# A change to a kernel

A Trainium2 kernel in raw Bass. Each change is traced through the code before it is run; then its result is given, and at the end why.

## The inputs

From the reference program:

~~~python
D_MODEL = 1024
BATCH = 1
SEQ = 1024
DEPTH = 1
MIX_WIDTH = D_MODEL
HEAD_DIM = 64
ATTN_WIDTH = MIX_WIDTH // 2
N_Q_HEADS = ATTN_WIDTH // HEAD_DIM
N_KV_HEADS = 2
KV_WIDTH = N_KV_HEADS * HEAD_DIM
TOK_WIDTH = MIX_WIDTH - ATTN_WIDTH
N_TOK_HEADS = TOK_WIDTH // HEAD_DIM
N_IN = ATTN_WIDTH + 2 * KV_WIDTH + 2 * TOK_WIDTH
CHUNK = 128
Q_BLOCK = 128
GRID_W = 64
ROPE_THETA = 10000.0
D_FF = 2816
CONV_W = 3
N_MOD = 6
EPS = 1e-6
SSM_D_INNER = D_MODEL
SSM_HEAD_DIM = 64
SSM_HEADS = SSM_D_INNER // SSM_HEAD_DIM
SSM_GROUPS = 4
SSM_STATE = 128
SSM_CONV = 4
SSM_CHUNK = 128
SSM_CONV_DIM = SSM_D_INNER + 2 * SSM_GROUPS * SSM_STATE
ATT_D = D_MODEL
ATT_HEAD_DIM = 64
ATT_HEADS = ATT_D // ATT_HEAD_DIM
ATT_BLOCK = 128
RMS_EPS = 1e-6
IN_SPLITS = (SSM_D_INNER, SSM_CONV_DIM, SSM_HEADS, ATT_D, ATT_D, ATT_D, ATT_HEADS, ATT_D, D_MODEL, D_MODEL)
IN_COLS = SSM_D_INNER + SSM_CONV_DIM + SSM_HEADS + 4 * ATT_D + ATT_HEADS + 2 * D_MODEL
_drawn_inputs = setup_inputs
def setup_inputs(seed=0):
    out = dict(first_inputs(seed))
    for name, value in second_inputs(seed + 1).items():
        if name != "x":
            out[name + "_2"] = value
    return out
def setup_inputs(seed=0):
    import zlib
    import numpy as np
    out = dict(_drawn_inputs(seed))
    spreads = {}
    factors = {'b_ada': 2.739,
     'g_norm1': 3.273,
     'g_q': 8.0,
     'g_k': 8.0,
     'g_tok_v': 6.277,
     'b_s': 8.0,
     'g_attn_out': 3.711,
     'g_tok_out': 4.104,
     'g_norm2': 3.174,
     'b_conv': 8.0,
     'conv_b_2': 2.815}
    for name, (base, spread) in spreads.items():
        noise = np.random.default_rng([zlib.crc32(name.encode()), seed]).standard_normal(out[name].shape)
        drawn = base * np.exp(spread * noise) if base else spread * noise
        out[name] = __import__('jax').numpy.asarray(drawn.astype(out[name].dtype))
    for name, factor in factors.items():
        out[name] = (out[name] * factor).astype(out[name].dtype)
    return out
~~~

## The kernel

This version passes the check below. Parts that the changes do not touch are left out, as marked.

~~~python
from contextlib import ExitStack
import numpy as np
import concourse.bass as bass
from concourse import mybir
F32 = mybir.dt.float32
F32R = mybir.dt.float32r
ACT = mybir.ActivationFunctionType
ALU = mybir.AluOpType
AX = mybir.AxisListType.X
T = 1024
KT = 8
NFF = 22
# ... lines 13 to 15 left out
HALF = (slice(0, 512), slice(512, 1024))
# ... lines 17 to 74 left out
class Kernel:
    def __init__(self, nc, ctx, d):
# ... lines 77 to 79 left out
        def at(name, cols, dt, off):
            return nc.alloc_sbuf_tensor_at(name, [128, cols], dt, offset=base + off)
# ... lines 82 to 86 left out
        self.wf = at("wf", 24 * 1024, F32, 100 * kb)
        m = [196 * kb]
        def small(name, cols, dt=F32):
            t = at(name, cols, dt, m[0])
# ... lines 91 to 97 stand in the diff
        self.st = small("st", 64)
        self.idr = small("idr", 128, F32R)
        self.maskr = small("maskr", 128, F32R)
        self.rcol = small("rcol", 4)
        self.end = small("end", 128)
# ... lines 103 to 110 stand in the diff
        self.endv = self.end[:, :].rearrange("p (c h) -> p c h", h=16)
        self.tm = v3(self.w(23))
        self.xdt, self.xde, self.prev = (v3(self.w(i, 2), 256) for i in (6, 8, 10))
        self.ps = [nc.alloc_psum_tensor("ps%d" % i, [128, 1024], F32) for i in range(4)]
# ... lines 115 to 129 left out
    def at(self, *label):
        return self.known[label] if label in self.known else (None, 0)
    def w(self, i, n=1):
        return self.wf[:, i * 1024:(i + n) * 1024]
# ... lines 134 to 146 left out
    def small(self, key, cols):
        if key not in self.sm_of:
            self.sm_of[key] = sum(n for _, n in self.sm_of.values()), cols
        o, n = self.sm_of[key]
        assert o + n <= 256
        return self.sm[:, o:o + n]
    def bank(self, b):
        return self.ps[b // 2][:, (b % 2) * 512:(b % 2 + 1) * 512]
class Seven:
    def __init__(self, K, name, x, last, pairs, sums, sixth, mixed, highs, fourth=None):
        self.K, self.name, self.x, self.pairs = K, name, x, pairs
        self.sums, self.sixth, self.mixed_in, self.highs = sums, sixth, mixed, highs
# ... lines 159 to 206 left out
        K, t = self.K, {1: 2, 2: 3, 3: 1, 5: 4}.get(k)
# ... lines 208 to 232 left out
    def bank(self, i, k):
        return 4 + (7 * i + k) % 4
# ... lines 235 to 240 left out
class Engine:
    def __init__(self, K, name, op):
        self.K, self.name, self.op = K, name, op
# ... lines 244 to 251 left out
    def wait_ge(self, sem, n):
        if sem is not None and self.reached.get(sem.name, 0) < n:
            self.reached[sem.name] = n
            self.op.wait_ge(sem, n)
    def counts(self, sem_name, by, label):
        K = self.K
        K.value[sem_name] = K.value.get(sem_name, 0) + by
# ... lines 259 to 261 left out
    def done(self, *label):
        return self.counts(self.name + "_done", 1, label)
    def lands(self, sem_name, *label):
        return self.counts(sem_name, 16, label)
# ... lines 266 to 269 left out
        self.K.known[label] = self.K.sem(n), self.K.value.get(n, 0)
# ... lines 271 to 314 left out
    def tail(self, gen, *steps):
        next(gen)
        self.tails.append((gen, [self.clock + n for n in steps]))
# ... lines 318 to 334 left out
    a = r[:, 0:2048]
    return v3(a, 256), v3(r[:, 2048:4096], 256), v3(a.bitcast(F32), 256)
YT = (18, 19, 20, 21, 16, 17, 12, 13)
TOK_TMP = ((12, 11), (10, 19))
# ... lines 339 to 347 stand in the diff
def after_fillers(e, gen):
    while e.fillers:
        e.fill(1)
        yield
    yield from gen
# ... lines 353 to 361 left out
def steps(n):
    for _ in range(n):
        yield
class TensorEngine(Engine):
# ... lines 366 to 368 left out
    def bank_free(self, b):
        for label in self.emptied[b]:
            self.wait_ge(*self.K.at(*label))
    def empties(self, pair, *labels):
        self.emptied[2 * pair] = self.emptied[2 * pair + 1] = labels
    def consts(self):
        self.wait_ge(*self.K.at("const"))
    def modulation(self, i, m, n):
        K, a = self.K, self.K.htf[:, i * 1024:(i + 1) * 1024]
        self.consts()
# ... lines 379 to 387 left out
    def modulation_columns(self, m):
        K, row = self.K, self.K.w(ROWS[m])
        self.wait_ge(*K.at("row_copy", m))
        for j in range(2):
            t = self.op.matmul(K.bank(6 + m)[:, j:j + 1], row[0:1, j * 128:(j + 1) * 128],
                               K.c_one[0:1, 0:1], start=True, stop=True)
        t.then_inc(*self.done("column", m))
        self.emptied[6 + m] = (("mod", m),)
    def dense(self, key, pair, x, kt=KT, n0=0, nk=None, halves=(0, 1), bank=None, at=None,
              name=None):
        K = self.K
# ... lines 399 to 402 left out
        for h in halves:
# ... lines 404 to 406 left out
            for j in range(kt):
# ... lines 408 to 411 left out
                if j == 0:
                    self.bank_free(b)
# ... lines 414 to 448 left out
        K = self.K
        return lambda j, h: (K.hth(j), K.htl(j), (("hi", name, j, h), ("lo", name, j, h)))
    def sums(self, *args):
        self.run(self.sums_by_steps(*args))
    def sums_by_steps(self, tiles, after, ncol, pair, key, bank=0):
        K = self.K
        rhs = K.c_one[:, 0:1] if ncol == 1 else K.cst[:, 256:384:64]
        self.consts()
        for label in after:
            self.wait_ge(*K.at(*label))
        self.bank_free(2 * pair + bank)
        for c in range(8):
            o = 512 * bank + c * ncol
            for n, i in enumerate(tiles):
                t = self.op.matmul(K.ps[pair][:, o:o + ncol], K.w(i)[:, c * 128:(c + 1) * 128], rhs,
                                   start=(n == 0), stop=(n == len(tiles) - 1))
            if c == 7:
                t.then_inc(*self.done("sums", key))
                self.emptied[2 * pair + bank] = (("sqrt", key),)
            if c % 2:
                yield
    def spread(self, tmp, pair, key, taken):
        K = self.K
        for h in (0, 1):
            self.consts()
            self.wait_ge(*K.at("copied", key))
            self.bank_free(2 * pair + h)
            for c in range(4 * h, 4 * h + 4):
                t = self.op.transpose(K.ps[pair][:, c * 128:(c + 1) * 128],
                                      K.w(tmp)[:, c * 128:(c + 1) * 128], K.c_id)
            t.then_inc(*self.done("spread", key, h))
        self.empties(pair, *taken)
    def to_tokens(self, i, after, pair, key):
        K = self.K
        for h in (0, 1):
            self.consts()
            for label in after:
                self.wait_ge(*K.at(*label))
            self.bank_free(2 * pair + h)
            for c in range(4 * h, 4 * h + 4):
                t = self.op.transpose(K.ps[pair][:, c * 128:(c + 1) * 128],
                                      K.w(i)[:, c * 128:(c + 1) * 128], K.c_id)
            t.then_inc(*self.done("turned", key, h))
    def norm1(self):
        self.block()
        self.sums([8], [("xsq", 7)], 1, 2, "norm1")
# ... lines 495 to 500 left out
        self.load_to(18)
        self.ahead(self.K.tiles[0] - 1)
    def project1(self):
        K = self.K
# ... lines 505 to 523 stand in the diff
            self.empties(p % 2, ("vcopy",))
            yield
            self.to_tokens(18 + 2 * (p % 2), [("vcopy",)], 2, "v1")
            self.empties(2, ("vstack", 1))
            yield
        def u_tail(p, m):
            self.empties(3 if p == 13 else p % 2, ("u", m))
            yield
        def z_tail(p, m):
            y_i, s_i = 18 + 2 * (p % 2), 19 + 2 * (p % 2)
            y = K.w(y_i)
            self.empties(p % 2, ("zgelu", m))
            yield
            self.sums([s_i], [("zsquare", m)], 2, 2, ("in", 10 + m))
# ... lines 538 to 541 left out
            self.empties(3, ("ztokens", m))
# ... lines 543 to 545 left out
            for c in range(8):
                self.bank_free(4 + c // 4)
# ... lines 548 to 555 left out
            self.empties(2, ("zbias", m))
            yield
        def tail_of(p, n):
            if n < 5:
                return qk_tail(p, n)
            if n == 5:
                return v_tail(p, n)
            return u_tail(p, n - 6) if n < 10 else z_tail(p, n - 10)
        self.two(("in", 0), 0, ("in", 1), 1, x)
        for p, n in enumerate(ORDER):
            if p >= 2:
                at = self.fetch(("in", n), 1), self.block_of_key, self.next_tile - 1
                until = K.tiles[self.next_tile + 1]
                for c, _ in enumerate(self.dense(("in", n), 3 if p == 13 else p % 2, x, at=at)):
                    self.tick()
                    if c % 4 == 2 and self.next_block <= until:
# ... lines 572 to 578 stand in the diff
        K = self.K
        nk = (qt + 1) * 128 if causal else 1024
        pair = g % 2
        qs = K.wrr(q)[:, qt * 128:(qt + 1) * 128]
        for half in range((nk + 511) // 512):
# ... lines 584 to 586 left out
            self.bank_free(2 * pair + half)
# ... lines 588 to 591 left out
            if diag:
                self.consts()
# ... lines 594 to 600 left out
    def turn(self, A, g, qt, p, causal):
        K = self.K
        nk = qt + 1 if causal else 8
        par = g % 2 if nk <= 4 else 0
        self.consts()
        for half in range((nk + 3) // 4):
# ... lines 607 to 609 left out
            self.bank_free(4 + bk)
            for j in js:
                o = bk * 512 + (j - js[0]) * 128
                t = self.op.transpose(K.ps[2][:, o:o + 128], K.w(p)[:, j * 128:(j + 1) * 128],
                                      K.c_id)
            t.then_inc(*self.done("turn", A, g, half))
            self.emptied[4 + bk] = (("phi", A, g, half), ("plo", A, g, half))
    def back(self, A, g, qt, hi, lo, v, causal, ready):
        K = self.K
# ... lines 619 to 625 left out
        self.bank_free(6)
# ... lines 627 to 635 left out
        K = self.K
# ... lines 637 to 657 left out
        K = self.K
# ... lines 659 to 687 left out
    def ffn_sums(self, h):
        K = self.K
# ... lines 690 to 695 left out
        t.then_inc(*self.done("sums", "ffn", h))
        self.emptied[4 + h] = (("sqrt", "ffn", h),)
    def ffn_spread(self, h):
        K = self.K
# ... lines 700 to 707 left out
        K = self.K
# ... lines 709 to 733 left out
        K = self.K
# ... lines 735 to 751 left out
        K = self.K
# ... lines 753 to 765 left out
        K = self.K
# ... lines 767 to 775 left out
        K = self.K
# ... lines 777 to 836 left out
        at = {}
# ... lines 838 to 853 left out
        K = self.K
# ... lines 855 to 877 left out
        K = self.K
# ... lines 879 to 970 left out
        K = self.K
# ... lines 972 to 1041 left out
        K = self.K
# ... lines 1043 to 1067 left out
    def final_sums(self, h):
        K = self.K
# ... lines 1070 to 1078 left out
        t.then_inc(*self.done("sums", "final", h))
        self.emptied[0] = (("sqrt", "final", h),)
    def final_spread(self, h):
        K = self.K
# ... lines 1083 to 1102 left out
class ScalarEngine(Engine):
# ... lines 1104 to 1109 left out
        K = self.K
# ... lines 1111 to 1121 left out
        K = self.K
# ... lines 1123 to 1142 left out
    def sqrt(self, pair, ncol, scale, eps, key, bank=0):
        K = self.K
        r = K.small(key, 8 * ncol)
        self.wait_ge(*K.at("ones"))
        self.wait_ge(*K.at("sums", key))
# ... lines 1148 to 1153 left out
        K = self.K
# ... lines 1155 to 1164 left out
        K = self.K
# ... lines 1166 to 1174 left out
        K = self.K
# ... lines 1176 to 1180 left out
    def start(self):
        K = self.K
        self.wait_ge(*K.at("const"))
        self.op.activation(K.csilu, K.p("c", 0, 8), ACT.Silu).then_inc(*self.done("csilu"))
        self.op.activation(K.idr[:, :], K.c_id, ACT.Copy).then_inc(*self.done())
        self.op.activation(K.maskr[:, :], K.c_mask, ACT.Copy, scale=-NEG,
                           bias=NEG).then_inc(*self.done("maskr"))
    def norm1(self):
        K, w = self.K, self.K.w
        for j in range(8):
            self.wait_ge(*K.at("xT", j))
            if j == 0:
                self.op.activation(w(8), w(0), ACT.Square).then_inc(*self.done("xsq1", 0))
            else:
                if j > 2:
                    self.wait_ge(*K.at("xsq", j - 2))
                self.op.activation(w(9 + j % 2), w(j), ACT.Square).then_inc(*self.done("xsq1", j))
# ... lines 1198 to 1218 left out
        K = self.K
# ... lines 1220 to 1230 left out
        K = self.K
        ps = v3(K.ps[pair][:, :])
# ... lines 1233 to 1236 left out
    def project1(self):
        K, w = self.K, self.K.w
        self.attention = self.attend1()
        def qk_tail(p, n):
            y, s = w(18 + 2 * (p % 2)), w(19 + 2 * (p % 2))
            self.full("in", n)
            self.wait_ge(*K.at("lo", "norm1", 7, 1))
# ... lines 1244 to 1253 stand in the diff
            self.wait_ge(*K.at("normed", n))
            if n < 4:
                self.stack_high(y, (2 * n, 2 * n + 1), ("q", n))
            else:
# ... lines 1258 to 1268 left out
        def z_tail(p, m):
# ... lines 1270 to 1282 left out
            self.op.activation(s, y, ACT.Square).then_inc(*self.done("zsquare", m))
# ... lines 1284 to 1302 left out
        def tail_of(p, n):
            if n < 5:
                return qk_tail(p, n)
            if n == 5:
                return v_tail(p, n)
            return u_tail(p, n - 6) if n < 10 else z_tail(p, n - 10)
# ... lines 1309 to 1323 left out
        K = self.K
# ... lines 1325 to 1342 left out
        K = self.K
# ... lines 1344 to 1356 left out
        K = self.K
# ... lines 1358 to 1362 left out
    def attend1(self):
        K, w = self.K, self.K.w
        for s in range(-2, 66):
# ... lines 1366 to 1376 left out
            if s in (4, 8, 12, 16):
# ... lines 1378 to 1380 left out
                if j == 0:
                    self.op.activation(w(22), w(14), ACT.Square).then_inc(*self.done("toksq1", 0))
                else:
                    if j > 1:
                        self.wait_ge(*K.at("toksq", j - 1))
                    self.op.activation(w(23), w(14 + j),
                                       ACT.Square).then_inc(*self.done("toksq1", j))
            if s == 22:
                self.sqrt(3, 1, 1.0 / 512, K.eps, "tok", 1)
            if s in (36, 43, 50):
# ... lines 1391 to 1393 left out
                if j == 0:
                    self.op.activation(w(8), K.htlf(4),
                                       ACT.Square).then_inc(*self.done("attsq1", 0))
                else:
                    if j > 1:
                        self.wait_ge(*K.at("attsq", j - 1))
                    self.op.activation(w(9), K.htlf(4 + j),
                                       ACT.Square).then_inc(*self.done("attsq1", j))
            yield
    def att_square(self, c, part, last):
        K, w = self.K, self.K.w
# ... lines 1405 to 1409 left out
        K = self.K
# ... lines 1411 to 1414 left out
        K, w = self.K, self.K.w
# ... lines 1416 to 1441 left out
    def out_squares(self, h, n):
        K, w, c = self.K, self.K.w, HALF[h]
# ... lines 1444 to 1451 left out
        self.op.activation(w(20 + n % 2 if n else 22)[:, c], w(n)[:, c],
                           ACT.Square).then_inc(*self.done("x1sq1", h, n))
    def ffn_factor(self, h):
        K = self.K
        r = K.small(("ffn", h), 4)
        self.wait_ge(*K.at("sums", "ffn", h))
# ... lines 1458 to 1460 left out
        K, c = self.K, HALF[h]
# ... lines 1462 to 1466 left out
        K, w = self.K, self.K.w
# ... lines 1468 to 1531 left out
        K = self.K
# ... lines 1533 to 1537 left out
    def squares(self, h, n):
        K, w = self.K, self.K.w
# ... lines 1540 to 1546 left out
        self.op.activation(w(8 + n % 3 if n else 22)[:, c], w(n)[:, c],
                           ACT.Square).then_inc(*self.done("x2sq1", h, n))
    def norm_half(self, h):
        K, w = self.K, self.K.w
# ... lines 1551 to 1560 left out
        K = self.K
# ... lines 1562 to 1565 left out
        K = self.K
# ... lines 1567 to 1597 left out
        K, w = self.K, self.K.w
# ... lines 1599 to 1664 left out
    def ssm(self):
        K, w = self.K, self.K.w
# ... lines 1667 to 1694 left out
        def decay_from(g, q):
# ... lines 1696 to 1702 left out
            self.op.activation(e_t[a, :], x[a, :], ACT.Exp).then_inc(*self.done("from", g, q))
# ... lines 1704 to 1707 left out
        def norm(g):
            for pr in (0, 1):
# ... lines 1710 to 1713 left out
                self.op.activation(w((4, 5)[pr]), w(15 + pr),
                                   ACT.Square).then_inc(*self.done("ysq", g, pr))
# ... lines 1716 to 1763 left out
        K, w = self.K, self.K.w
# ... lines 1765 to 1865 left out
    def last(self):
        K, w = self.K, self.K.w
# ... lines 1868 to 1882 left out
        for h in (0, 1):
            c = HALF[h]
            for n in range(8):
# ... lines 1886 to 1894 left out
                self.op.activation(w(20 + n % 2 if n else 22)[:, c], bank,
                                   ACT.Square).then_inc(*self.done("osq", h, n))
# ... lines 1897 to 1904 left out
    def final_factor(self, h):
        K = self.K
        r = K.small(("final", h), 4)
        self.wait_ge(*K.at("sums", "final", h))
# ... lines 1909 to 1911 left out
        K = self.K
# ... lines 1913 to 1928 left out
class VectorEngine(Engine):
# ... lines 1930 to 1932 left out
        K = self.K
# ... lines 1934 to 1939 left out
        K = self.K
# ... lines 1941 to 1977 left out
        K = self.K
# ... lines 1979 to 1982 left out
        K = self.K
# ... lines 1984 to 1995 left out
        K = self.K
# ... lines 1997 to 2003 left out
        K = self.K
# ... lines 2005 to 2011 left out
        K = self.K
# ... lines 2013 to 2023 left out
        K = self.K
        ps = v3(K.ps[pair][:, :])
# ... lines 2026 to 2033 left out
        K, w = self.K, self.K.w
# ... lines 2035 to 2080 left out
            low(j, 1)
            if j < 4:
                y(j + 4, 1)
    def project1(self):
        K, w = self.K, self.K.w
# ... lines 2086 to 2092 stand in the diff
                self.wait_ge(*K.at("spread", ("in", n - 1), 1))
# ... lines 2094 to 2100 stand in the diff
            self.op.tensor_tensor(y, y, s, ALU.add).then_inc(*self.done("rot", n))
            self.wait_ge(*K.at("rot", n))
            self.wait_ge(*K.at("spread", ("in", n), 1))
            self.op.tensor_tensor(y, y, K.ps[2][:, :], ALU.mult).then_inc(*self.done("normed", n))
# ... lines 2105 to 2114 left out
        def z_tail(p, m):
# ... lines 2116 to 2119 left out
            self.wait_ge(*K.at("sums", ("in", n)))
# ... lines 2121 to 2143 left out
        def tail_of(p, n):
            if n < 5:
                return qk_tail(p, n)
            if n == 5:
                return v_tail(p, n)
            return u_tail(p, n - 6) if n < 10 else z_tail(p, n - 10)
        self.fetch(("in", 0), 1)
        self.fetch(("in", 1), 1)
        for p, n in enumerate(ORDER):
# ... lines 2153 to 2161 left out
            self.tail(tail_of(p, n), *tail_steps(p))
        self.last_tails()
    def top(self, A, g, h, qt, p, causal):
        K = self.K
        nk = (qt + 1) * 128 if causal else 1024
        m = K.st[:, 4 * (g % 16):4 * (g % 16) + 1]
        ps = K.ps[g % 2][:, 0:nk]
# ... lines 2169 to 2183 left out
        K = self.K
# ... lines 2185 to 2190 left out
        K = self.K
# ... lines 2192 to 2205 left out
        K = self.K
# ... lines 2207 to 2212 left out
        K = self.K
# ... lines 2214 to 2234 left out
        K, w = self.K, self.K.w
# ... lines 2236 to 2244 left out
        K, w = self.K, self.K.w
# ... lines 2246 to 2254 left out
        K, w = self.K, self.K.w
# ... lines 2256 to 2299 left out
        K, w, c = self.K, self.K.w, HALF[h]
# ... lines 2301 to 2313 left out
        K = self.K
# ... lines 2315 to 2321 left out
        K, w, c = self.K, self.K.w, HALF[h]
# ... lines 2323 to 2333 left out
        K, w, c = self.K, self.K.w, HALF[h]
# ... lines 2335 to 2339 left out
        K, w = self.K, self.K.w
# ... lines 2341 to 2408 left out
        K, w, st = self.K, self.K.w, self.K.up
# ... lines 2410 to 2435 left out
        K = self.K
# ... lines 2437 to 2443 left out
        K, w = self.K, self.K.w
# ... lines 2445 to 2469 left out
        K, w = self.K, self.K.w
# ... lines 2471 to 2488 left out
        K, w = self.K, self.K.w
# ... lines 2490 to 2498 left out
        K = self.K
        self.low(K.w(j), K.hth(j), K.htl(j), h, "ssm", j, h)
    def down(self):
        K = self.K
# ... lines 2503 to 2524 left out
    def gates(self):
        K, w = self.K, self.K.w
        st = K.gate
        def sums():
            for t, i, j, ready in ((1, 3, 1, ()), (3, 0, 3, (1,)), (2, 0, 1, (3, 1)), (4, 4, 2, (2,))):
                for m in (0, 1):
                    for n in range(8):
                        self.wait_ge(*K.at("lo", "ssm", n, 1))
                    for r in ready:
                        self.wait_ge(*K.at("t", "gate", r, 2 * m))
                    x = (st.value(i, m) if i else
                         v3(w(4 + 2 * m, 2), 1024)[:, :, HALF[1]])
                    self.op.tensor_tensor(st.value(t, m), x, st.value(j, m),
                                          ALU.subtract).then_inc(*self.done("t", "gate", t, 2 * m))
                    self.mark("t", "gate", t, 2 * m + 1)
# ... lines 2540 to 2601 left out
    def ssm(self):
        K, w = self.K, self.K.w
# ... lines 2604 to 2624 left out
        def decay(g, q):
# ... lines 2626 to 2628 left out
            self.wait_ge(*K.at("from", g, q))
# ... lines 2630 to 2634 left out
        def norm(g):
# ... lines 2636 to 2648 left out
            self.wait_ge(*K.at("sums", ("ssm", g)))
# ... lines 2650 to 2672 left out
        for g in range(4):
# ... lines 2674 to 2726 left out
            for pr in (0, 1):
# ... lines 2728 to 2731 left out
                self.wait_ge(*K.at("from", g, 2 * pr))
                self.wait_ge(*K.at("from", g, 2 * pr + 1))
# ... lines 2734 to 2752 left out
        K, w = self.K, self.K.w
# ... lines 2754 to 2819 left out
        K, w = self.K, self.K.w
# ... lines 2821 to 2875 left out
        K = self.K
# ... lines 2877 to 2884 left out
        K, w, c = self.K, self.K.w, HALF[h]
# ... lines 2886 to 2890 left out
        K, w, c = self.K, self.K.w, HALF[h]
# ... lines 2892 to 2907 left out
class GpSimd(Engine):
# ... lines 2909 to 2911 left out
        K = self.K
# ... lines 2913 to 2938 left out
        K = self.K
# ... lines 2940 to 2947 left out
    def project1(self):
        K, w = self.K, self.K.w
        self.attention = self.attend1()
        def qk_tail(p, n):
            y = w(18 + 2 * (p % 2))
            yield
            self.wait_ge(*K.at("scaled", n))
            self.wait_ge(*K.at("rotated", n))
            self.wait_ge(*K.at("rope", 0))
# ... lines 2957 to 2974 left out
        K = self.K
# ... lines 2976 to 2983 left out
        K, w = self.K, self.K.w
# ... lines 2985 to 3002 left out
        K, w = self.K, self.K.w
# ... lines 3004 to 3023 left out
        K = self.K
# ... lines 3025 to 3029 left out
        K = self.K
# ... lines 3031 to 3051 left out
        K, w = self.K, self.K.w
# ... lines 3053 to 3066 left out
        K, w = self.K, self.K.w
# ... lines 3068 to 3078 left out
        K, w = self.K, self.K.w
# ... lines 3080 to 3123 left out
        K = self.K
# ... lines 3125 to 3130 left out
        K, w = self.K, self.K.w
# ... lines 3132 to 3176 left out
        K, w = self.K, self.K.w
# ... lines 3178 to 3192 left out
        K, w, c, n = self.K, self.K.w, HALF[h], 4
# ... lines 3194 to 3214 left out
class SyncEngine(Engine):
# ... lines 3216 to 3219 left out
    def load(self, i):
        K = self.K
# ... lines 3222 to 3234 left out
        self.op.dma_start(K.raw[:, s * 1024:(s + 1) * 1024],
                          K.d["wst"][K.place[i]]).then_inc(*self.lands("raw%d" % s, "raw", i))
# ... lines 3237 to 3249 left out
    def load_pair(self, st, i, *ts):
        K = self.K
        for t in ts if i < st.n else ():
            self.wait_ge(*K.at(*st.raw_after(i, t)))
            self.op.dma_start(st.raw(i, t), K.d["wst"][K.place_apart[st.pairs[i][t]]]
                              ).then_inc(*self.lands(st.raw_sem(i, t), "raw_of", st.name, i, t))
# ... lines 3256 to 3259 left out
    def start(self):
        K, d, w = self.K, self.K.d, self.K.w
        self.op.dma_start(K.par[:, :], d["par"]).then_inc(*self.lands("const"))
        self.op.dma_start(K.cst[:, :], d["cst"]).then_inc(*self.lands("const"))
        self.op.dma_start(K.bsb[:, :], d["bsb"]).then_inc(*self.lands("const", "const"))
        for j in range(8):
            self.op.dma_start(w(j), d["xT"][j * 128:(j + 1) * 128, :]
                              ).then_inc(*self.lands("x_in%d" % j, "xT", j))
        self.c_rows(23, 0)
        for j in range(EARLY):
# ... lines 3270 to 3272 left out
            self.op.dma_start(K.htf[:, j * 1024:(j + 1) * 1024], d["wst"][j]
                              ).then_inc(*self.lands("early%d" % j, "early", j))
    def c_rows(self, t, u):
        self.op.dma_start(self.K.w(t), self.K.d["crow"].partition_broadcast(128)
                          ).then_inc(*self.lands("crow", "crow", u))
    def norm1(self):
        K, d = self.K, self.K.d
# ... lines 3280 to 3282 left out
        for j in (0, 1):
            self.op.dma_start(K.w(14 + j), d["rope"][j]
                              ).then_inc(*self.lands("rope%d" % j, "rope", j))
        self.ahead(K.tiles[0] - 1)
    def project1(self):
        K = self.K
        def token_weights():
            yield
# ... lines 3291 to 3296 stand in the diff
            if p >= 2:
                self.fetch(("in", n), 1)
                until = K.tiles[self.next_tile + 1]
                for c in range(16):
# ... lines 3301 to 3306 stand in the diff
    def attend1(self):
        K, d = self.K, self.K.d
        self.wait_ge(*K.at("scores", 1, 63))
        for j in range(8):
            self.op.dma_start(K.w(j), d["xT"][j * 128:(j + 1) * 128, :]
                              ).then_inc(*self.lands("x_in%d" % j, "x_again", j))
    def mix_out1(self):
        K = self.K
        def store(h, n):
            self.wait_ge(*K.at("x1", h, n))
            self.op.dma_start(K.d["x1"][n][:, HALF[h]], K.w(n)[:, HALF[h]]
                              ).then_inc(*self.lands("xres_out%d" % n, "stored_x1", h, n))
# ... lines 3319 to 3332 left out
    def ffn(self):
        K, d, w = self.K, self.K.d, self.K.w
        def store(f):
            self.wait_ge(*K.at("glu", f))
            self.op.dma_start(d["g"][f], w(CONV[f % 3][0])
                              ).then_inc(*self.lands("g_out%d" % (f % 3), "stored_g", f))
# ... lines 3339 to 3358 left out
    def glu_back(self, n):
        K = self.K
# ... lines 3361 to 3374 left out
        self.op.dma_start(K.w(14 + n % GSLOTS)[:, 512:1024], K.d["g"][f][:, HALF[h]]
                          ).then_inc(*self.lands("g_in%d" % (n % GSLOTS), "g_in", n))
    def down(self):
        K = self.K
        for h in (0, 1):
            for f in range(NFF):
# ... lines 3381 to 3385 left out
                if h == 0 and 4 <= f < 12:
                    self.wait_ge(*K.at("stored_x1", 1, f - 4))
                    self.op.dma_start(K.w(f - 4), K.d["x1"][f - 4]
                                      ).then_inc(*self.lands("x_in%d" % (f - 4), "x1_back", f - 4))
# ... lines 3390 to 3398 left out
        self.op.dma_start(K.d["r1"], K.w(13)).then_inc(*self.lands("r1_out", "stored_r1"))
    def gates(self):
        K, d, w = self.K, self.K.d, self.K.w
        st = K.gate
        def store_gs(j):
            self.wait_ge(*K.at("gate", j))
            self.op.dma_start(d["gs"][j], w(21 + j % 2)
                              ).then_inc(*self.lands("gate_out%d" % (j % 2), "stored_gs", j))
        def store(i, t):
            if i >= 0:
                name, n = st.pairs[i][t]
                self.wait_ge(*K.at("gated_by", i, t))
                self.op.dma_start(d[name][n], w(21 if t else 22)
                                  ).then_inc(*self.lands("gate_out%d" % (1 - t), "stored_gated", i, t))
# ... lines 3413 to 3419 left out
        self.op.dma_start(d["rows"][0:16], w(19)[32:48, :]
                          ).then_inc(*self.lands("rows_out0", "rows_out", 0))
        self.op.dma_start(d["rows"][16:32], w(19)[64:80, :]
                          ).then_inc(*self.lands("rows_out1", "rows_out", 1))
# ... lines 3424 to 3433 left out
    def store_residual(self, h, j):
        K = self.K
        c = HALF[h]
        self.wait_ge(*K.at("x2", h, j))
        self.op.dma_start(K.d["xres"][j][:, c], K.w(j)[:, c]
                          ).then_inc(*self.lands("xres_out%d" % j, "stored_xres", j, h))
    def rows(self, g, q):
        K, d = self.K, self.K.d
        hd = 4 * g + q
        self.op.dma_start(K.w(DT[q]), d["rows"][hd:hd + 1, :].partition_broadcast(128)
                          ).then_inc(*self.lands("rows%d" % q, "rows", hd))
    def ssm(self):
        K, d, w = self.K, self.K.d, self.K.w
# ... lines 3447 to 3490 left out
    def attend2(self):
        K, d, w = self.K, self.K.d, self.K.w
# ... lines 3493 to 3498 left out
        def silu_z(p):
# ... lines 3500 to 3503 left out
            self.op.dma_start(d["za"][p], w(23)).then_inc(*self.lands("gate_out0", "stored_za", p))
        def gate(p):
# ... lines 3506 to 3509 left out
            self.op.dma_start(d["ga"][p], w(8)
                              ).then_inc(*self.lands("gate_out1", "stored_ga", p))
            yield
        def sums(p):
            for hh in (0, 1):
                if p:
                    self.wait_ge(*K.at("top", 2, 16 * (p - 1) + 8 * hh + 7))
                else:
                    self.wait_ge(*K.at("ydiag", 3, 1, 1))
                self.op.dma_start(w(20 + hh), d["rows"][16 + 2 * p + hh:17 + 2 * p + hh, :]
                                  .partition_broadcast(128)
                                  ).then_inc(*self.lands("fcum%d" % hh, "fcum", 2 * p + hh))
# ... lines 3522 to 3528 left out
        for p in range(8):
# ... lines 3530 to 3548 left out
            self.op.dma_start(d["ya"][p], w(22)
                              ).then_inc(*self.lands("ya_out%d" % p, "stored_ya", p))
    def load_ys(self, h):
        K = self.K
        self.wait_ge(*K.at("full", "za", 7, h))
        for j in range(8):
            for n, tile in enumerate((K.hth(j), K.htl(j))):
                self.op.dma_start(tile[:, HALF[h]].bitcast(F32), K.d["ys"][n, j][:, HALF[h]]
                                  ).then_inc(*self.lands("ys_in%d" % (j + 8 * h), "ys", j, h))
    def last(self):
        K, d, w = self.K, self.K.d, self.K.w
        def load(n):
# ... lines 3561 to 3569 left out
            self.op.dma_start(w(2 * n + 1), d["ya"][n]
                              ).then_inc(*self.lands("ya_in%d" % n, "ya_in", n))
            if n >= 4:
                self.wait_ge(*K.at("ya", n - 4))
            self.op.dma_start(w(16 + n % 4), d["za"][n]
                              ).then_inc(*self.lands("za_in%d" % (n % 4), "za_in", n))
            if n >= 4:
                self.wait_ge(*K.at("stored_m1", n - 4))
            self.op.dma_start(w(20 + n % 4), d["gs"][n]
                              ).then_inc(*self.lands("gs_in%d" % n, "gs_in", n))
# ... lines 3580 to 3583 left out
        for n in range(8):
# ... lines 3585 to 3587 left out
            self.op.dma_start(d["m1"][n], w(20 + n % 4)
                              ).then_inc(*self.lands("m1_out%d" % n, "stored_m1", n))
            load(n + 3)
        for n in range(8):
# ... lines 3592 to 3596 left out
            self.op.dma_start(w(20 + n % 2), d["ga"][n]
                              ).then_inc(*self.lands("ga_in%d" % (n % 2), "ga_in", n))
            self.wait_ge(*K.at("stored_m1", n))
            self.op.dma_start(w(22 + n % 2), d["m1"][n]
                              ).then_inc(*self.lands("m1_in%d" % (n % 2), "m1_in", n))
# ... lines 3602 to 3604 left out
        self.op.dma_start(w(16), d["r1"]).then_inc(*self.lands("r1_in", "r1_in"))
        for n in range(8):
            self.op.dma_start(w(8 + n), d["xres"][n]
                              ).then_inc(*self.lands("xres_in%d" % n, "xres_in", n))
# ... lines 3609 to 3618 left out
    def store_result(self, h, n):
        K = self.K
        self.wait_ge(*K.at("result", h, n))
        self.op.dma_start(K.d["out"][n * 128:(n + 1) * 128, HALF[h]], K.w(n)[:, HALF[h]]
                          ).then_inc(*self.lands("result_out"))
# ... lines 3624 to 3640 left out
        K = Kernel(nc, ctx, d)
        for program in (sp_program, act_program, pool_program, pe_program, dve_program):
            program(K, Counting())
        K.value = {}
# ... lines 3645 to 3663 left out
def layout(x, c, w_ada, b_ada, g_norm1, w_in, g_q, g_k, g_tok_v, w_s, b_s, g_attn_out, g_tok_out,
# ... lines 3665 to 3668 left out
    def cols(v):
        return np.ascontiguousarray(np.asarray(v).reshape(-1, 128).T)
# ... lines 3671 to 3679 left out
    dtf = np.zeros((1024, 128), f)
# ... lines 3681 to 3685 left out
    wst = np.empty((max(place) + 1, 128, 1024), f)
    for i, (kind, name, n) in zip(place, s):
        if kind == "a":
            blk = w_ada[0][n * 512:(n + 1) * 512, name * 1024 + 768:(name + 1) * 1024]
            wst[i] = blk.reshape(4, 128, 256).transpose(1, 0, 2).reshape(128, 1024)
# ... lines 3691 to 3694 left out
        else:
            blk = wmap[twice(name)][:, n * 128:(n + 1) * 128].reshape(8, 128, 128)
            if twice(name) == "out":
                blk = np.concatenate([blk[4:], blk[:4]])
            wst[i] = blk.transpose(1, 0, 2).reshape(128, 1024)
    par = np.zeros((128, NPAR), f)
# ... lines 3701 to 3709 left out
    put("gq", np.tile(g_q[0], 2)[:, None])
    put("gk", np.tile(g_k[0], 2)[:, None])
    put("gv", np.tile(g_tok_v[0], 2)[:, None])
    put("gao", cols(g_attn_out[0]))
    put("gto", cols(g_tok_out[0]))
    put("wc", np.concatenate([cols(w_conv[0][j]) for j in range(3)], 1))
    put("bc", cols(b_conv[0]))
    put("wc2", np.concatenate([cols(conv_w_2[0][j]) for j in range(4)], 1))
    put("bc2", cols(conv_b_2[0]))
    rowb = np.zeros((128, 1), f)
# ... lines 3720 to 3722 left out
    rowa = np.zeros((128, 1), f)
    rowa[0:16, 0] = a_log_2[0]
    put("rowa", rowa)
    put("dskip", cols(np.repeat(d_skip_2[0], 64)))
    put("gssm", cols(ssm_norm_g_2[0]))
    bsb = np.repeat(np.asarray(b_s[0]).reshape(4, 2, 1, 128), 64, axis=2)
    bsb = bsb.reshape(4, 128, 128).transpose(1, 0, 2).reshape(128, 512)
    wsT = np.asarray(w_s[0]).transpose(2, 0, 1).reshape(128, 1024)
    cst, rope = constants()
    return {"wst": wst, "xT": np.ascontiguousarray(np.asarray(x[0]).T),
            "crow": np.ascontiguousarray(np.asarray(c)[0:1]), "cst": cst, "par": par,
            "bsb": np.ascontiguousarray(bsb), "rope": rope, "wsT": np.ascontiguousarray(wsT)}
# ... lines 3735 to 3760 stand in the diff
    from concourse.bass_utils import run_bass_kernel_spmd
    nc = bacc.Bacc("TRN2", target_bir_lowering=False, num_devices=1)
    arrays = layout(**{n: np.asarray(a) for n, a in inputs.items()})
    args = {n: nc.dram_tensor("in_" + n, a.shape, mybir.dt.from_np(a.dtype),
# ... lines 3765 to 3771 left out
    return np.ascontiguousarray(np.asarray(got).T)[None]
~~~

## The check

Each version is built for the chip and then run in the instruction-level simulator with its race detector on. The run must end, and the outputs must be finite and agree with the reference within bounds. A version can fail by a data race, a semaphore race, a deadlock, NaN or inf, wrong values, a read of memory that it has not written, or a refusal by the build. The simulator fills memory that was never written with NaN and refuses most reads of bytes that still belong to an earlier tile.

## Change 1, to the kernel above

~~~diff
--- before.py
+++ after.py
@@ -91,7 +91,7 @@
             m[0] += (cols * 4 + 31) // 32 * 32
             assert base + m[0] <= nc.sbuf_usable_end, m[0]
             return t
-        self.cst = small("cst", 7 * 128)
+        self.cst = small("cst", 6 * 128)
         self.par = small("par", NPAR)
         self.bsb = small("bsb", 512)
         self.col = small("col", 128)
@@ -103,8 +103,8 @@
         self.dec = small("dec", 128)
         self.sm = small("sm", 256)
         self.sm_of = {}
-        self.c_id, self.c_one, self.c_bd, self.c_perm, self.c_last, self.c_mask, self.mask01 = (
-            self.cst[:, 128 * i:128 * i + 128] for i in range(7))
+        self.c_id, self.c_one, self.c_bd, self.c_last, self.c_mask, self.mask01 = (
+            self.cst[:, 128 * i:128 * i + 128] for i in range(6))
         self.eps, self.eps64, self.onev = (self.rcol[:, j:j + 1] for j in range(3))
         self.csilu = self.col[:, 0:8]
         self.decv = self.dec[:, :].rearrange("p (c h) -> p c h", h=16)
@@ -339,9 +339,9 @@
 ROWS = (8, 22)
 def tail_steps(p):
     if p < 2:
-        return ((3, 8), (9, 14))[p]
+        return ((5, 10), (12, 17))[p]
     if ORDER[p] < 5:
-        return 4, 9
+        return 6, 11
     if ORDER[p] == 5:
         return (4,)
     return (4, 8, 12, 17) if ORDER[p] >= 10 else (2,)
@@ -505,19 +505,10 @@
         x = self.hidden("norm1")
         self.attention = self.attend1()
         def qk_tail(p, n):
-            y, s = 18 + 2 * (p % 2), 19 + 2 * (p % 2)
+            s = 19 + 2 * (p % 2)
             self.empties(p % 2, ("square", n), ("scaled", n))
             yield
-            self.sums([s], [("square", n)], 2, 2, ("in", n))
-            self.consts()
-            self.wait_ge(*K.at("scaled", n))
-            for h in (0, 1):
-                self.bank_free(6 + h)
-                t = self.op.matmul(K.bank(6 + h), K.c_perm, K.w(y)[:, HALF[h]], start=True,
-                                   stop=True)
-            t.then_inc(*self.done("rotated", n))
-            self.empties(3, ("sined", n))
-            yield
+            yield from self.sums_by_steps([s], [("square", n)], 2, 2, ("in", n))
             self.spread(22, 2, ("in", n), [("normed", n)])
             yield
         def v_tail(p, n):
@@ -572,7 +563,11 @@
                         self.block()
                     if p == 13 and c in (8, 12):
                         next(self.attention)
-            self.tail(tail_of(p, n), *tail_steps(p))
+            steps = tail_steps(p)
+            if n < 5:
+                a, b = steps
+                steps = a - 2, a - 1, a, a + 1, b - 1
+            self.tail(tail_of(p, n), *steps)
         self.last_tails()
         self.mark("stage", "project1")
     def scores(self, A, g, h, qt, q, kh, kl, causal, ready):
@@ -1244,10 +1239,10 @@
             if n >= 2:
                 self.wait_ge(*K.at("rot", n - 2))
                 self.wait_ge(*K.at("stacklo", "q", n - 2))
-            self.op.activation(s, K.ps[p % 2][:, :], ACT.Square).then_inc(*self.done("square", n))
             self.op.activation(y, K.ps[p % 2][:, :], ACT.Copy,
                                scale=K.p("gq") if n < 4 else
                                K.p("gk")).then_inc(*self.done("scaled", n))
+            self.op.activation(s, K.ps[p % 2][:, :], ACT.Square).then_inc(*self.done("square", n))
             yield
             self.sqrt(2, 2, 1.0 if n < 4 else 1.0 / 64, K.eps64 if n < 4 else K.eps, ("in", n))
             yield
@@ -2086,7 +2081,7 @@
         COS, SIN = w(14), w(15)
         self.attention = self.attend1()
         def qk_tail(p, n):
-            y, s = w(18 + 2 * (p % 2)), w(19 + 2 * (p % 2))
+            y, s = w(18 + 2 * (p % 2)), w(n)
             yield
             self.reciprocal(16, ("in", n))
             if n:
@@ -2094,7 +2089,7 @@
             self.copy_out(16, 2, 22, ("in", n))
             self.wait_ge(*K.at("rotated", n))
             self.wait_ge(*K.at("rope", 1))
-            self.op.tensor_tensor(s, K.ps[3][:, :], SIN, ALU.mult).then_inc(*self.done("sined", n))
+            self.op.tensor_tensor(s, s, SIN, ALU.mult).then_inc(*self.done("sined", n))
             yield
             self.wait_ge(*K.at("sined", n))
             self.wait_ge(*K.at("cosined", n))
@@ -3291,6 +3286,15 @@
             self.wait_ge(*K.at("spread", ("in", 4), 1))
             self.op.dma_start(K.w(22), K.d["wsT"]).then_inc(*self.lands("token_weights", "wsT"))
             yield
+        def rotated(p, n):
+            y = K.w(18 + 2 * (p % 2))
+            yield
+            self.wait_ge(*K.at("scaled", n))
+            for b in range(8):
+                a = 16 * (b ^ 1)
+                self.op.dma_start(K.w(n)[16 * b:16 * b + 16, :], y[a:a + 16, :]).then_inc(
+                    *self.lands("rotated%d" % n, *(("rotated", n) if b == 7 else ())))
+            yield
         self.fetch(("in", 0), 1)
         self.fetch(("in", 1), 1)
         for p, n in enumerate(ORDER):
@@ -3301,6 +3305,8 @@
                     self.tick()
                     if c % 4 == 2 and self.next_block <= until:
                         self.block()
+            if n < 5:
+                self.tail(rotated(p, n), 1)
             if n == 5:
                 self.tail(token_weights(), *tail_steps(p))
         self.last_tails()
@@ -3735,26 +3741,22 @@
 def constants():
     f = np.float32
     i = np.arange(128)
-    cst = np.zeros((7, 128, 128), f)
+    cst = np.zeros((6, 128, 128), f)
     cst[0] = np.eye(128)
     cst[1] = 1.0
     cst[2] = (i[:, None] // 64 == i[None, :] // 64)
-    for m in range(128):
-        if m % 32 < 16:
-            cst[3, m + 16, m] = -1.0
-        else:
-            cst[3, m - 16, m] = 1.0
-    cst[4, 127, :] = 1.0
-    cst[5] = (i[:, None] >= i[None, :])
-    cst[6] = (i[:, None] <= i[None, :])
-    cst = np.ascontiguousarray(cst.transpose(1, 0, 2).reshape(128, 896))
+    cst[3, 127, :] = 1.0
+    cst[4] = (i[:, None] >= i[None, :])
+    cst[5] = (i[:, None] <= i[None, :])
+    cst = np.ascontiguousarray(cst.transpose(1, 0, 2).reshape(128, 768))
     t = np.arange(1024)
     inv = np.power(f(10000.0), -np.arange(0, 32, 2, dtype=f) / f(32)).astype(f)
     ar = ((t // 64).astype(f)[:, None] * inv[None, :]).astype(f)
     ac = ((t % 64).astype(f)[:, None] * inv[None, :]).astype(f)
     ang = np.concatenate([ar, ar, ac, ac], 1).T
     ang = np.concatenate([ang, ang], 0)
-    rope = np.stack([np.cos(ang), np.sin(ang)]).astype(f)
+    sign = np.where(i % 32 < 16, -1.0, 1.0)[:, None]
+    rope = np.stack([np.cos(ang), sign * np.sin(ang)]).astype(f)
     return cst, rope
 def kernel(**inputs):
     import concourse.bacc as bacc
~~~

### Trace

1. The hunks, in order.
 - `small("cst", 6 * 128)`: the constant tile loses 512 bytes per partition.
 - The views lose `c_perm`; last, mask and mask01 move to indices 3, 4, 5.
 - `tail_steps`: (3,8),(9,14) become (5,10),(12,17), and 4,9 becomes 6,11.
 - PE `qk_tail`: the rotation matmul into banks 6 and 7, its increment and `empties(3, ("sined", n))` go; the sums become stepped.
 - PE loop: a list of five steps for n < 5.
 - ACT `qk_tail`: the Copy into y now precedes the Square into s.
 - DVE `qk_tail`: `s` becomes `w(n)`, and SIN is multiplied in place there instead of from `K.ps[3]`.
 - SP: new `rotated(p, n)`, eight DMAs of 16 partitions from y into `K.w(n)`, on semaphore `rotated%d`, with a tail at step 1.
 - `constants()`: six planes, and the sign folded into the sine.

2. Constants. Planes 0, 1, 2 keep identity, ones and block diagonal. Plane 3 has row 127 of ones (`c_last`), plane 4 is i>=j (`c_mask`), plane 5 is i<=j (`mask01`). The names unpack in the same order over `range(6)`. The width 768 equals 6*128. `K.cst[:, 256:384:64]` still falls in `c_bd`. This closes.

3. Does the DMA rotation compute the same thing? The old matrix gave out[m] = -y[m+16] for m%32 < 16 and y[m-16] otherwise. For b=0, a=16: rows 0..15 receive y rows 16..31, and the sine sign is -1. For b=1, a=0: rows 16..31 receive rows 0..15 with sign +1. For b=7, a=96: rows 112..127 receive rows 96..111. The values agree, and each operand steps partitions through dim 0 only.

4. Can the wait on `rotated` pass early? `lands` adds 16 per DMA on one semaphore per n: 16, 32, ... 128. Only b=7 carries the label, so `K.at("rotated", n)` is 128, the full sum of all eight. An intermediate mix cannot reach 128 with a piece missing. The Trainium skill's DMA page says only the full count means the data landed. n has its own semaphore, so no two n mix. This closes for DVE, which waits before reading, and for GpSimd, which waits `rotated` before its cosine part changes y.

5. Does the DMA read y after it is written? SP has `self.wait_ge(*K.at("scaled", n))`, and `scaled` is on the ACT Copy itself. The next writer of y, two tails later, waits `rot` n-2, and that comes after DVE waited `rotated`. The reordered Copy and Square both read `K.ps[p % 2]`, and the pair is freed only by both labels. This closes.

6. Do the PE steps fit? The generator stops at its first yield inside `tail`. `sums_by_steps` yields at c = 1, 3, 5, 7, so four resumes, and the fifth resume runs `spread`. The list has a-2, a-1, a, a+1, b-1: five. For p=0 they are 3, 4, 5, 6, 9; for p=1, 10, 11, 12, 13, 16. Sums use bank 4, released through `("sqrt", key)`, and `spread` begins with `bank_free`. Nothing in the tail still needs banks 6 and 7. The count closes. The local name `steps` hides the module function, but no printed line of PE `project1` calls that function.

7. Who owns the new destination `w(n)`, n = 0..4? At the start it holds xT. ACT waits `lo norm1 7 1` before the Copy, and SP waits for that Copy, so the x tiles have been consumed as far as the printed lines show. That is the prior use. The later use is the question: where do the q stacks go?

8. ACT runs `self.wait_ge(*K.at("normed", n))` and then `self.stack_high(y, (2 * n, 2 * n + 1), ("q", n))`. The body is left out, but `scores` reads `K.wrr(q)[:, ...]` by tile number, eight q heads need eight tiles, and SP reloads xT into `w(j)` for j = 0..7 only after `("scores", 1, 63)`. That wait makes sense when w(0)..w(7) are the q tiles read by the scores. So n=0 stacks into w(0), w(1); n=1 into w(2), w(3); n=2 into w(4), w(5).

9. Trip n=0: the DMA fills w(0), DVE multiplies and adds, then `normed 0`, then the stack writes w(0) and w(1). Within its own tile the order holds through `rot` and `normed`.

10. Trip n=1: the DMAs of `rotated(1, 1)` write w(1) once `scaled 1` has been reached. Units 0 and 1 are projected together (`self.two(...)`), so both first tail parts run near each other, and SP has no wait on `stackhi` or any other label of q 0. ACT's stack of n=0 writes w(1) after `normed 0` alone, and `normed 0` depends on `spread` of unit 0, `rotated 0`, `sined 0`, and not on `rotated 1`. No printed wait orders the DMA writes of w(1) with the ACT write of w(1).

11. Can the step counts separate them harmlessly? For tail 0 the last parts are at clock 10; for tail 1 DVE's sine part is at 12 and its add at 17. Thus ACT issues the q-0 stack into w(1) around 10 while w(1) must still carry the rotated copy for n=1 until 17. DVE then does `tensor_tensor(s, s, SIN, ALU.mult)` in place on w(1), also with no wait on the stack write. If the stack comes first, the DMA or the multiply destroys head 1; if later, it destroys the rotated rows. Every order is bad, and the accesses are unordered across DMA, ACT and DVE.

12. Remaining trips. n=2 uses w(2), owned by the stack of n=1; n=3 uses w(3), also n=1; n=4 uses w(4), owned by n=2. ACT's wait `stacklo q n-2` before the tail of n=2 covers q 0, which w(2) does not need. For n=4 it covers q 2, so that write is ordered but overwrites finished q data of head 4. Wrong values would follow there even with perfect ordering.

13. Does SP deadlock? SP waits `scaled n` at step 1, after the weight loads of the neighbouring units. `scaled` needs the product n, whose weights were fetched before, and ACT's waits for `lo norm1 7 1` and, for n >= 2, for `rot` and `stacklo` of n-2, which of SP's rotation DMAs need only earlier ones. No cycle shows in the printed lines.

14. Weighing. The constants, signs, semaphore count and PE steps hold. The destination tile does not: w(n) collides with the q stacks at w(2n), w(2n+1), first at w(1) with n=1 against n=0. The first form met is an unordered pair, the `rotated1` DMA or DVE's in-place multiply against ACT's stack write, so the race detector should report it before the comparison of values. The wrong q heads rank second. The remaining doubt is the unprinted body of `stack_high`.

Verdict before the run: it fails with a data race (chance of passing: 7 in 100).

### Result

The version failed with a data race.

~~~text
RaceCondition: Single-core race (core 0)
WRITE(wr_53) without proper synchronization with prior op WRITE(wf_54) that updates rotated1 to 80, but this WRITE only waited on rotated1 >= 0. The prior op is SDMA packets on HWDGE queue of SP (qSPDynamicHW) engines 0,1,2,3,4,5,6,7,8,9,10,11,12,13,14,15 (#49 on engine 0).
Prior Instruction I-25150 :  SP DMACopy out=[dt.float32@wf_54_set+1573888:[[24576, 16], [1, 1024]]] in=[dt.float32@wf_54_set+1986560:[[24576, 16], [1, 1024]]] queue=qSPDynamicHW mode=Copy oob_is_err=True cce_op=AluOpType.bypass single_packet=False ant_dge_precooked=False  update:S[rotated1]+=16
Current Instruction I-14728 : ACT Activation out=[dt.float32r@wr_53_set+1573888:[[24576, 64], [1, 1024]]] in=[dt.float32@wf_54_set+1591296:[[24576, 64], [1, 1024]], 0, 1, 0] func=ActivationFunctionType.Copy  update:S[act_done]++1
~~~

## Trying a fix

Step 10 of the trace found it. 1573888 is partition 64 of `w(1)`: `I-25150`, fifth of eight (hence `rotated1` at 80), wrote the rotated copy there, and ACT's `I-14728`, stacking from tile 18, waited on `rotated1` only for 0.

~~~diff
--- before.py
+++ after.py
@@ -2082,5 +2082,5 @@
         self.attention = self.attend1()
         def qk_tail(p, n):
-            y, s = w(18 + 2 * (p % 2)), w(n)
+            y, s = w(18 + 2 * (p % 2)), w(19 + 2 * (p % 2))
             yield
             self.reciprocal(16, ("in", n))
@@ -3291,7 +3291,9 @@
             yield
             self.wait_ge(*K.at("scaled", n))
+            self.wait_ge(*K.at("sums", ("in", n)))
+            s = K.w(19 + 2 * (p % 2))
             for b in range(8):
                 a = 16 * (b ^ 1)
-                self.op.dma_start(K.w(n)[16 * b:16 * b + 16, :], y[a:a + 16, :]).then_inc(
+                self.op.dma_start(s[16 * b:16 * b + 16, :], y[a:a + 16, :]).then_inc(
                     *self.lands("rotated%d" % n, *(("rotated", n) if b == 7 else ())))
             yield
@@ -3307,5 +3309,5 @@
                         self.block()
             if n < 5:
-                self.tail(rotated(p, n), 1)
+                self.tail(rotated(p, n), tail_steps(p)[0] + 1)
             if n == 5:
                 self.tail(token_weights(), *tail_steps(p))
~~~

The square tile 19 or 21 is free once PE's `sums` has read it; waiting for that label orders the DMAs after ACT and PE, and `rot` guards the tile's reuse. SP resumes at a+1, where PE finishes the sums, with no printed block call between DVE's wait at a and that tick. The risks are a cycle through left-out scheduling code, or a second race in the new PE order. Chance of passing: 80 in 100.

The patched version passed the check.

The run confirms that the copy back in square tile 19 or 21 passes the check; the patched version was not run on a chip. The patch cures the fault and keeps the DMA rotation. The copy must now also wait for the square and PE's sums, because its new destination is the tile that they write and read. The wait and the later SP step were not tested apart, so the run does not prove that the step was needed. No further printed place needs mending.

## Why change 1 failed

A write must be ordered, by its own wait or through a chain of others, after an earlier write to the same bytes by another engine or by a DMA that SP issued; the message reports that ACT's write was not. The change put the rotated rows of unit n in `w(n)`, and for n = 1 that is the tile into which unit 0's stack puts head 1. Before the change the rotated rows stood in `K.ps[3]`, and DVE's sine product went to the tile of the squares, so neither touched a q tile. PE's `bank_free` and ACT's `self.wait_ge(*K.at("rot", n - 2))` protected these places.

A chip would likely be harmed (not run): the overview page of the Trainium skill calls unsynchronised access to one memory a real hazard, and here head data or rotated rows are overwritten.

The trace in hindsight. The forecast before the first run was right, and step 10 decided it. Steps 11 and 14 overreach in one part, the claim that DVE's in-place multiply has no order with ACT's stack write. All of ACT's increments go to the one counter `act_done`. By the shared `tail_steps`, unit 0's stack (clock 10) likely precedes unit 1's `sqrt` (clock 12). DVE's `reciprocal` of unit 1 needs that `sqrt`, so its wait should cover the stack too, although the bodies are left out. The multiply would still spoil head 1. Step 5 is also loose in calling the next writer of y the one two tails later: DVE's `tensor_tensor(y, y, s, ALU.add)` writes y in the same tail. It comes after DVE's wait for `rotated`, and GpSimd's cosine part, which also changes y in that tail, comes after GpSimd's own wait for `rotated`, so the step's conclusion holds.

Steps 8, 10 and 11 rested on the left-out body of `stack_high`; the message settles it for `w(1)`, and the tiles of the later units still rest on the arguments `(2 * n, 2 * n + 1)`. Step 7's claim about consumed x tiles was not tested apart. Step 13's absence of a deadlock was not reached by the failing run; the patched version ran to its end, but with a further wait and a later SP step. The second fault, finished q tiles overwritten for later units, was not reached either; the patched version lacks it, because its copies go to tiles 19 and 21.

To carry over. When a result is moved to another tile, list which tiles the neighbouring units' outputs occupy, such as 2n and 2n+1, and check the new tile against them, with the order between each pair of accesses of which one writes.
